# A change to a kernel

A Trainium2 kernel in raw Bass. Each change is traced through the code before it is run; then its result is given, and at the end why.

## The inputs

From the reference program:

~~~python
D_MODEL = 1024
BATCH = 1
SEQ = 512
DEPTH = 1
MIX_WIDTH = D_MODEL
MLSTM_WIDTH = D_MODEL // 2
MLSTM_HEADS = 4
MLSTM_HEAD_DIM = MLSTM_WIDTH // MLSTM_HEADS
CHUNK = 64
CONV_WIDTH = 4
POOL_WIDTH = MIX_WIDTH - MLSTM_WIDTH
POOL_WINDOWS = (2, 4, 8, 16)
POOL_GROUP = POOL_WIDTH // len(POOL_WINDOWS)
N_IN = 4 * MLSTM_WIDTH + 2 * MLSTM_HEADS + POOL_WIDTH
MEM_LEN = 256
XATTN_HEADS = 4
XATTN_HEAD_DIM = D_MODEL // XATTN_HEADS
N_EXPERTS = 16
N_GROUPS = 4
EXPERTS_PER_GROUP = N_EXPERTS // N_GROUPS
TOP_K = 2
D_EXPERT = D_MODEL // 4
MOE_BLOCK = 128
DEEPNORM_ALPHA = (2 * DEPTH) ** 0.25
DEEPNORM_BETA = (8 * DEPTH) ** -0.25
LN_EPS = 1e-5
GRID_W = 64
CTX_LEN = 256
N_MIXERS = 3
HY_ORDER = 2
HY_FILTER_WIDTH = 64
HY_EMB_DIM = 33
HY_INNER_MLPS = 2
HY_DECAY_TARGET = 1e-2
HY_SHORT_DECAY_PCT = 0.3
HY_LONG_DECAY_PCT = 1.5
RW_HEAD_DIM = 64
RW_HEADS = D_MODEL // RW_HEAD_DIM
RW_DECAY_LORA = max(32, int(round(1.8 * D_MODEL ** 0.5 / 32)) * 32)
RW_GN_EPS = 64e-5
def setup_inputs(seed=0):
    out = dict(first_inputs(seed))
    for name, value in second_inputs(seed + 1).items():
        if name != "x":
            out[name + "_2"] = value
    return out
def setup_inputs(seed=0):
    import zlib
    import numpy as np
    out = dict(_drawn_inputs(seed))
    spreads = {}
    factors = {'b_i': 64.0,
     'head_norm_g': 4.231,
     'router_bias': 2.877,
     'ln_moe_b': 2.857,
     'hy_b_in_2': 3.639,
     'hy_conv_b_2': 3.456,
     'hy_f_b1_2': 2.795,
     'hy_f_freq_2': 8.0,
     'hy_b_out_2': 3.732,
     'pool_scale': 3.311}
    for name, (base, spread) in spreads.items():
        noise = np.random.default_rng([zlib.crc32(name.encode()), seed]).standard_normal(out[name].shape)
        drawn = base * np.exp(spread * noise) if base else spread * noise
        out[name] = __import__('jax').numpy.asarray(drawn.astype(out[name].dtype))
    for name, factor in factors.items():
        out[name] = (out[name] * factor).astype(out[name].dtype)
    return out
~~~

## The kernel

This version passes the check below. Parts that the changes do not touch are left out, as marked.

~~~python
from contextlib import ExitStack
import concourse.bass as bass
from concourse import mybir
P = 128
D = 1024
KD = D // P
S = 512
ST = S // P
MEM = 256
HEADS = 4
DH = 128
XDH = 256
NE = 16
NGRP = 4
FE = 256
FF = 2048
EPG = NE // NGRP
BLOCKS = 7
ORDER1 = [0, 1, 3, 4, 2, 6, 7, 5, 9, 10, 8, 11]
CAP = 64
POOLW = (2, 4, 8, 16)
HW = 64
EMB = 33
UNIT = 2048
COLS = UNIT // KD
RING = 12
ALPHA = 2.0 ** 0.25
LN_EPS = 1e-5
MOD_EPS = 1e-6
NEG = -1.0e30
F32 = mybir.dt.float32
ALU = mybir.AluOpType
ACT = mybir.ActivationFunctionType
AX = mybir.AxisListType.X
STREAM = [("in", 10), ("mix", 4), ("xkv", 8), ("xq", 4), ("xo", 4), ("mod", 24), ("hyin", 12), ("hyout", 4)]
BASE = {}
_n = 0
for _name, _units in STREAM:
    BASE[_name] = _n
    _n += _units
UNITS = _n
VECS = [("conv", 32), ("head_g", 4), ("pool_scale", 4), ("ln_mix_g", 8), ("ln_mix_b", 8), ("ln_x_g", 8),
        ("ln_x_b", 8), ("ln_moe_g", 8), ("ln_moe_b", 8), ("mod_b", 48), ("ln_g2", 16), ("ln_b2", 16),
        ("hy_b_in", 24), ("hy_conv_w", 72), ("hy_conv_b", 24), ("hy_f_bias", 16), ("hy_b_out", 8), ("c", 8)]
VAT = {}
_n = 0
for _name, _units in VECS:
    VAT[_name] = _n
    _n += _units
NVEC = _n
TWO_PI = 6.283185307179586
PI_HI = 6.28125
PI_LO = TWO_PI - PI_HI
ROUND = 12582912.0
PI_IN = 3.1415925
class Count:
    def __init__(self, sem):
        self.sem, self.n, self.i, self.per, self.first = sem, 0, None, 0, 0
    def at(self, more=0):
        v = self.n + more
        return v if self.i is None else v + self.i * self.per
    def inc(self, ins, by=1):
        ins.then_inc(self.sem, by)
        self.n += by
    def enter(self, i, per):
        self.i, self.per, self.first = i, per, self.n
    def leave(self, rounds):
        assert self.n - self.first == self.per, (self.n - self.first, self.per)
        self.n, self.i = self.first + self.per * rounds, None
class Banks:
    def __init__(self, psum, banks, filled, emptied):
        self.psum, self.banks = psum, banks
        self.filled, self.emptied = Count(filled), Count(emptied)
    def bank(self, more=0):
        return self.psum[:, self.banks[(self.filled.n + more) % len(self.banks)], :]
def build(nc, ins, out):
    with ExitStack() as ctx:
        def sb(name, shape):
            return ctx.enter_context(nc.sbuf_tensor(name, shape, F32))
        def sem(name):
            return ctx.enter_context(nc.semaphore(name))
        ring = sb("ring", [P, RING, UNIT])
        arena = sb("arena", [P, 6, KD * S])
        psum = ctx.enter_context(nc.psum_tensor("psum", [P, 8, 512], F32))
        ones = sb("ones", [P, P])
        mean_w = sb("mean_w", [P, P])
        ident = sb("ident", [P, P])
        iota = sb("iota", [P, CAP])
        vec = sb("vec", [P, NVEC])
        fvec = sb("fvec", [HW, 4])
        fw1 = sb("fw1", [EMB, HW])
        fw2 = sb("fw2", [HW, 2, HW])
        gbias = sb("gbias", [HEADS, 2])
        wgate = sb("wgate", [P, KD, 8])
        pool16 = sb("pool16", [P, 4, 16])
        router = sb("router", [P, 2, KD, NE])
        rbias = sb("rbias", [P, NE])
        lower = sb("lower", [P, NE, NE])
        csil = sb("csil", [P, KD, 32])
        tri4 = sb("tri4", [NGRP, NGRP])
        gcol = sb("gcol", [NGRP, 8 + BLOCKS + 1])
        block_group = ctx.enter_context(nc.sbuf_tensor("block_group", [1, 8], mybir.dt.int32))
        slot1 = sb("slot1", [P, ST])
        gate_loc = sb("gate_loc", [P, ST, EPG])
        gate_blk = sb("gate_blk", [P, 8, EPG])
        modc = sb("modc", [P, 48])
        modp = sb("modp", [P, 48])
        modg = sb("modg", [P, 8])
        filt_rn = sb("filt_rn", [P, 16])
        acol = sb("acol", [P, ST, HEADS])
        tiny = sb("tiny", [P, 4, 8])
        route = sb("route", [P, 6, ST * NE])
        gates = sb("gates", [P, ST, NE])
        slot = sb("slot", [P, ST, NE + 2])
        aff = sb("aff", [P, ST, NE + 2])
        epsv = sb("epsv", [P, 1])
        def vcol(name, j):
            return vec[:, VAT[name] + j:VAT[name] + j + 1]
        def region(r, at=0, tiles=KD, width=S):
            return arena[:, r, at:at + tiles * width].rearrange("p (k n) -> p k n", k=tiles)
        dft_f = region(0).rearrange("p (a k) n -> p a k n", a=2)
        h_fwd, h_bwd = region(1, 0, ST), region(1, 2048, ST)
        h_even, h_odd = region(2, 0, ST), region(2, 2048, ST)
        k_out = region(3)
        abs_sum = region(4, 0, ST)
        mlp = region(4, 2048, 4)
        abs_tmp = region(4, 3072, 1)[:, 0, :]
        fw3 = arena[0:HW, 5, :]
        x = region(0)
        qk = region(1)
        conv = region(2)
        v_tok, o_gate = region(3, 0, ST), region(3, 2048, ST)
        u_pad = arena[:, 4, 0:528]
        pool_a = arena[:, 4, 528:1056]
        pool_b = arena[:, 4, 1056:1584]
        rows = [arena[0:HEADS, 4, 1584 + 512 * n:2096 + 512 * n] for n in range(4)]
        mixed = region(5)
        decay = region(2, 0, ST)
        hn = region(2, 2048, 4)
        mem_t, k_x = region(3, 0, KD, MEM), region(3, 2048, KD, MEM)
        v_x = region(4, 0, 2, D)
        p_exp = region(4, 2048, 4, MEM)
        p_t = region(4, 3072, 2)
        q_x, o_x = region(5), region(1)
        x_tok = region(1, 0, ST, D)
        place = region(2, 0, ST, D)
        place_t = region(5, 0, BLOCKS + 1, S)
        g_rows = [arena[0:NGRP, 5, 512 * n:512 * n + 512] for n in range(3)]
        y1 = region(3)
        iota_d = arena[:, 4, 0:D]
        silu1 = region(4, 0, 2, FE)
# ... lines 152 to 155 left out
        hid_t = region(4, 3584, 4, P)
        pos = region(5)
        h2 = region(4)
        u_hy = [region(1), region(2), region(3)]
# ... lines 160 to 168 left out
        hid2, silu2 = region(3, 0, 1, FF), region(3, 2048, 1, FF)
        hid2_t = region(4, 0, FF // P, P)
        scat = arena[:, 4, 2048:2560]
        aff_t = arena[0:NE, 4, 2560:3072]
        work_t = arena[0:NE, 4, 3072:3584]
        mask_t = arena[0:NE, 4, 3584:4096]
        hpad = arena[:, 5, 0:2 * (S + 2)].rearrange("p (b n) -> p b n", b=2)
        scratch = sb("scratch", [P, 2, S])
        last_row = scratch[:, 0, :].rearrange("p (k n) -> p k n", k=ST)
        poolw = scratch[:, 1, :].rearrange("p (k n) -> p k n", k=4)
        ln_r = ptmp = scratch
        top8 = sb("top8", [NE, 8])
        in_group4 = route[:, 2, 16:32]
        s_arrived = [sem(f"arrived{r}") for r in range(RING)]
        s_used = sem("units_used")
        s_ma, s_ea = sem("act_filled"), sem("act_emptied")
        s_md, s_ed = sem("dve_filled"), sem("dve_emptied")
        s_const = sem("pool_consts")
        s_vec = sem("vectors_in")
        s_cf = sem("dft_in")
        s_step = sem("dve_step")
        s_astep = sem("act_step")
        s_mlp = sem("mlp_arg")
        s_sin = sem("mlp_sine")
        s_hw = sem("taps_windowed")
        s_eo = sem("taps_even_odd")
        s_kst = sem("filter_stored")
        s_kout = sem("filter_copied")
        s_abs = sem("taps_abs_sum")
        s_csil = sem("c_silu")
        s_mrow = sem("mod_row_read")
        s_mm = sem("mod_columns")
        s_mread = sem("mod_columns_read")
        s_x = sem("x_in")
        s_gb = sem("gate_rows")
        s_gl = sem("gate_ln")
        s_conv = sem("conv_done")
        s_qk = sem("qk_ready")
        s_upad = sem("pool_input")
        s_pool = sem("pool_done")
        s_row = sem("rows_ready")
        s_exp = sem("decay_exp")
        s_tri = sem("decay_masked")
        s_rv = sem("inverse_var")
        s_rstd = sem("rstd")
        s_hn = sem("head_square")
        s_ho = sem("head_out")
        s_den = sem("den_abs")
        s_res = sem("residual_sum")
        s_lnc = sem("ln_centred")
        s_lnq = sem("ln_square")
        s_lnm = sem("ln_scaled")
        s_lno = sem("ln_out")
        s_mem = sem("mem_in")
        s_xs = sem("scores_shifted")
        s_xe = sem("scores_exp")
        s_xp = sem("probs_ready")
        s_pread = sem("probs_read")
        s_em = sem("den_floor")
        s_ohg = sem("gated_onehots")
        s_aff = sem("affinities")
        s_r0 = sem("logits_shifted")
        s_r1 = sem("logits_exp")
        s_gt = sem("group_masks")
        s_blk = sem("block_groups")
        s_start = sem("group_blocks")
        s_sm = sem("place_rows")
        s_pl = sem("places")
        s_iota = sem("iota_ready")
        s_slot = sem("place_columns")
        s_si1 = sem("silu1")
        s_hid = sem("hidden1")
        s_mt, s_et = sem("blk_filled"), sem("blk_emptied")
        s_my, s_ey = sem("out_filled"), sem("out_emptied")
        s_pos = sem("pos_in")
        s_px = sem("pos_added")
        s_hz = sem("hy_pad_zero")
        s_uc = sem("hy_conv")
        s_zt = sem("z_tok_ready")
        s_k = sem("spectrum_product")
        s_z1 = sem("z_next")
        s_ys = sem("hy_out_scaled")
        s_top = sem("top_ready")
        s_oh = sem("onehots")
        s_si2 = sem("silu2")
        s_hid2 = sem("hidden2")
        s_y0 = sem("y2_zero")
        s_g2 = sem("moe2_groups_a")
        s_out = sem("out_stored")
        note = {}
        block = ctx.enter_context(nc.Block())
        @block.sync
        def _(sp):
            used = Count(s_used)
            turn = [0]
            def load(src, dst_shape=None):
                slot_ = turn[0] % RING
                if used.i is not None or turn[0] >= RING:
                    sp.wait_ge(s_used, used.at(1 - RING))
                dst = ring[:, slot_, :]
                if dst_shape is not None:
                    dst = dst_shape(dst)
                sp.dma_start(dst, src).then_inc(s_arrived[slot_], 16)
                used.n += 1
                turn[0] += 1
            small = [(vec[:], ins["vecs"]), (fvec[:], ins["fvecs"]), (fw1[:], ins["fw1"]), (fw2[:], ins["fw2"]),
                     (mlp[0:EMB, 3, :], ins["zfeat"]), (gbias[:], ins["gbias"]), (wgate[:], ins["wgate"]),
                     (poolw, ins["poolw"]), (pool16[:], ins["pool16"]), (last_row, ins["last_row"]),
                     (router[:], ins["router"]), (rbias[:], ins["rbias"].broadcast_to([P, NE])),
                     (tri4[:], ins["tri4"]), (lower[:], ins["lower"].broadcast_to([P, NE, NE])), (fw3, ins["fw3"])]
            for dst, src in small:
                sp.dma_start(dst, src).then_inc(s_vec, 16)
            sp.dma_start(dft_f, ins["dft"][0:2].rearrange("a p (k n) -> p a k n", k=ST)).then_inc(s_cf, 16)
            for half in range(2):
                load(ins["window"][half])
            sp.wait_ge(s_ma, 8 * 4)
            sp.dma_start(x, ins["x"]).then_inc(s_x, 16)
            for u in range(14):
                load(ins["stream"][BASE["in"] + u])
            sp.wait_ge(s_ho, HEADS)
            sp.dma_start(mem_t, ins["mem"]).then_inc(s_mem, 16)
            for u in range(16 + 24):
                load(ins["stream"][BASE["xkv"] + u])
            sp.wait_ge(s_blk, 1)
            with sp.Fori(0, BLOCKS) as i:
                used.enter(i, RING)
                group = sp.value_load(block_group[0:1, bass.ds(i, 1)], min_val=0, max_val=NGRP - 1)
                for j in ORDER1:
                    load(ins["moe1"][group, j])
                used.leave(BLOCKS)
            turn[0] += RING * (BLOCKS - 1)
            for u in range(12):
                load(ins["stream"][BASE["hyin"] + u])
            sp.wait_ge(s_lnc, 2 * KD + 1)
            sp.dma_start(pos, ins["pos"]).then_inc(s_pos, 16)
            for order in range(2):
                for half in range(2):
                    load(ins["dft"][0])
                    load(ins["dft"][1])
                    if order == 0 and half == 0:
                        sp.wait_ge(s_kst, 16 * 4)
                    c = 2 * half + order
                    load(ins["spectra"][c, :, 0:4, :], lambda d: d.rearrange("p (k n) -> p k n", k=4))
                    load(ins["spectra"][c, :, 4:8, :], lambda d: d.rearrange("p (k n) -> p k n", k=4))
                    load(ins["dft"][2])
                    load(ins["dft"][3])
            for u in range(4):
                load(ins["stream"][BASE["hyout"] + u])
            with sp.Fori(0, NE // 2) as i:
                used.enter(i, 48)
                for name in ("w1", "w3"):
                    for k in range(KD):
                        for e in range(2):
                            load(ins[name][2 * i + e, k])
                for k in range(KD):
                    for e in range(2):
                        load(ins["w2"][2 * i + e, k].rearrange("(a p) n -> p a n", a=2),
                             lambda d: d.rearrange("p (a n) -> p a n", a=2))
                used.leave(NE // 2)
            sp.wait_ge(s_lno, 8 * 7)
            sp.dma_start(out, x).then_inc(s_out, 16)
            sp.wait_ge(s_out, 16)
        @block.gpsimd
        def _(pool):
            pool.memset(ones[:], 1.0).then_inc(s_const, 1)
            pool.memset(mean_w[:], 1.0 / D).then_inc(s_const, 1)
            pool.memset(ident[:], 0.0).then_inc(s_const, 1)
            pool.memset(csil[:], 0.0).then_inc(s_const, 1)
            pool.memset(slot[:], -1.0).then_inc(s_const, 1)
            pool.memset(aff[:], 0.0).then_inc(s_const, 1)
            pool.memset(epsv[:], 0.0).then_inc(s_const, 1)
            pool.wait_ge(s_const, 7)
            pool.affine_select(out=ident[:], in_=ident[:], compare_op=ALU.not_equal, fill=1.0, base=0,
                               pattern=[[-1, P]], channel_multiplier=1).then_inc(s_const, 1)
            pool.iota(iota[:], pattern=[[1, CAP]], base=0, channel_multiplier=0,
                      allow_small_or_imprecise_dtypes=True).then_inc(s_const, 1)
            for h in range(HEADS):
                for j in range(ST):
                    pool.wait_ge(s_exp, ST * h + j + 1)
                    blk = decay[:, j, P * j:P * j + P]
                    pool.affine_select(out=blk, in_=blk, compare_op=ALU.is_ge, fill=0.0, base=0,
                                       pattern=[[1, P]], channel_multiplier=-1).then_inc(s_tri, 1)
            pool.wait_ge(s_lnc, KD + 1)
            pool.iota(iota_d, pattern=[[1, D]], base=0, channel_multiplier=0,
                      allow_small_or_imprecise_dtypes=True).then_inc(s_iota, 1)
        @block.tensor
        def _(pe):
            bk_a = Banks(psum, [0, 1, 2, 3], s_ma, s_ea)
            bk_d = Banks(psum, [4, 5, 6, 7], s_md, s_ed)
            unit_no = Count(s_used)
            turn = [0]
            owed = []
            keep = [0]
            def begin(b):
                if b.filled.i is not None or b.filled.n >= len(b.banks):
                    pe.wait_ge(b.emptied.sem, b.filled.at(1 - len(b.banks)))
                return b.bank()
            def mm(o, lhs, rhs, start, stop, ends=None, tr=False):
                if tr:
                    ins_ = pe.transpose(o, lhs, rhs)
                else:
                    ins_ = pe.matmul(o, lhs, rhs, start=start, stop=stop)
                if ends is not None:
                    ends.filled.inc(ins_)
                elif len(owed) > keep[0]:
                    ins_.then_inc(owed.pop(0), 1)
                return ins_
            def read(b, ago=0):
                pe.wait_ge(b.emptied.sem, b.filled.at(-ago))
            def unit():
                slot_ = turn[0] % RING
                turns = turn[0] // RING + 1
                v = 16 * turns if unit_no.i is None else unit_no.i * (16 * unit_no.per // RING) + 16 * turns
                pe.wait_ge(s_arrived[slot_], v)
                turn[0] += 1
                unit_no.n += 1
                return ring[:, slot_, :]
            def used():
                owed.append(s_used)
            def enter(i, rounds, per_units, per_a, per_d):
                unit_no.enter(i, per_units)
                bk_a.filled.enter(i, per_a)
                bk_d.filled.enter(i, per_d)
                return turn[0], rounds
            def leave(entry):
                t0, rounds = entry
                for c_ in (unit_no, bk_a.filled, bk_d.filled):
                    c_.leave(rounds)
                turn[0] = t0 + unit_no.per * rounds
            def project(units, rhs, b, n=S):
                for _u in range(units):
                    w = unit()
                    for j in range(COLS // P):
                        o = begin(b)
                        for k in range(KD):
                            mm(o[:, 0:n], w[:, COLS * k + P * j:COLS * k + P * j + P], rhs[:, k, :],
                               k == 0, k == KD - 1, b if k == KD - 1 else None)
                    used()
            def project_tok(units, lhs, tiles, b):
                for _u in range(units):
                    w = unit()
                    for t in range(tiles):
                        o = begin(b)
                        for k in range(KD):
                            mm(o[:, 0:COLS], lhs[:, k, P * t:P * t + P], w[:, COLS * k:COLS * k + COLS],
                               k == 0, k == KD - 1, b if k == KD - 1 else None)
                    used()
            def to_tokens(src):
                for t in range(ST):
                    for half in range(2):
                        o = begin(bk_a)
                        for n in range(4):
                            mm(o[:, P * n:P * n + P], src[:, 4 * half + n, P * t:P * t + P], ident[:], True, True,
                               bk_a if n == 3 else None, tr=True)
            ln_no = [0]
            def summed(k):
                pe.wait_ge(s_ed, bk_d.filled.n - KD + k + 1)
            def layer_norm(src, sq, ready, tail=lambda: None):
                o = begin(bk_d)
                for k in range(KD):
                    ready(k)
                    mm(o, mean_w[:], src[:, k, :], k == 0, k == KD - 1, bk_d if k == KD - 1 else None)
                tail()
                o = begin(bk_d)
                for k in range(KD):
                    pe.wait_ge(s_lnq, KD * ln_no[0] + k + 1)
                    mm(o, mean_w[:], sq[:, k, :], k == 0, k == KD - 1, bk_d if k == KD - 1 else None)
                ln_no[0] += 1
# ... lines 437 to 447 left out
            for c in range(4):
# ... lines 449 to 457 left out
                if order == 1:
                    used()
                for r in range(8):
                    o = begin(bk_a)
# ... lines 462 to 478 left out
            def modulation(first, last):
                for u in range(first, last + (last == 24)):
                    if u < 24:
# ... lines 482 to 488 left out
                        note["mod", u] = bk_a.filled.n
                        used()
                    if u > 0:
                        pe.wait_ge(s_ea, note["mod", u - 1])
# ... lines 493 to 514 left out
            o = begin(bk_a)
            pe.wait_ge(s_row, 1)
            for t in range(ST):
                mm(o[:, HEADS * t:HEADS * t + HEADS], rows[0][:, P * t:P * t + P], ident[0:HEADS, 0:HEADS],
                   True, True, bk_a if t == ST - 1 else None, tr=True)
            pe.wait_ge(s_row, 2)
            pe.wait_ge(s_em, 1)
            for h in range(HEADS):
                pick = ident[0:HEADS, h:h + 1].broadcast_to([HEADS, P])
                o = begin(bk_a)
                mm(o, pick, rows[2], True, True, bk_a)
                pe.wait_ge(s_qk, KD)
                for j in range(ST):
                    o = begin(bk_d)
                    mm(o[:, P * j:S], qk[:, 4 + h, P * j:P * j + P], qk[:, h, P * j:S], True, True, bk_d)
                den = begin(bk_a)
                note["den", h] = bk_a.filled.n
                e_bc = begin(bk_d)
                mm(e_bc, pick, rows[3], True, True, bk_d)
                read(bk_d, 1)
                for j in range(ST):
                    mm(den[:, P * j:S], ones[:], decay[:, j, P * j:S], j == 0, j == ST - 1,
                       bk_a if j == ST - 1 else None)
                num = begin(bk_d)
                for j in range(ST):
                    mm(num[:, P * j:S], v_tok[:, j, P * h:P * h + P], decay[:, j, P * j:S], j == 0,
                       j == ST - 1, bk_d if j == ST - 1 else None)
                read(bk_d)
                o = begin(bk_d)
                mm(o, ones[:], hn[:, 0, :], True, True, bk_d)
                o = begin(bk_d)
                pe.wait_ge(s_hn, h + 1)
                mm(o, ones[:], hn[:, 1, :], True, True, bk_d)
            pe.wait_ge(s_ho, HEADS)
            project(4, mixed, bk_d)
            def keys_values():
                pe.wait_ge(s_mem, 16)
                project(4, mem_t, bk_a, MEM)
                project_tok(4, mem_t, 2, bk_a)
            layer_norm(region(1), region(2), summed, keys_values)
            pe.wait_ge(s_lno, KD)
            project(4, x, bk_a)
            read(bk_a)
            note["scores"] = bk_d.filled.n
            for h in range(HEADS):
                for t in range(ST):
                    o = begin(bk_d)
                    for i in range(2):
                        mm(o[:, 0:MEM], q_x[:, 2 * h + i, P * t:P * t + P], k_x[:, 2 * h + i, :],
                           i == 0, i == 1, bk_d if i == 1 else None)
                pe.wait_ge(s_xp, ST * (h + 1))
                for m in range(2):
                    o = begin(bk_a)
                    for t in range(ST):
                        mm(o[:, P * t:P * t + P], p_exp[:, t, P * m:P * m + P], ident[:], True, True,
                           bk_a if t == ST - 1 else None, tr=True)
                owed.append(s_pread)
                read(bk_a)
                for i in range(2):
                    o = begin(bk_a)
                    for m in range(2):
                        mm(o, v_x[:, m, P * (2 * h + i):P * (2 * h + i) + P], p_t[:, m, :], m == 0, m == 1,
                           bk_a if m == 1 else None)
            read(bk_a)
            project(4, o_x, bk_d)
            layer_norm(region(2), region(3), summed)
            pe.wait_ge(s_lno, 2 * KD)
            pe.wait_ge(s_csil, 1)
            note["router"] = bk_a.filled.n
            o = begin(bk_a)
            for t in range(ST):
                for k in range(KD):
                    mm(o[:, NE * t:NE * t + NE], x[:, k, P * t:P * t + P], router[:, 0, k, :], k == 0,
                       k == KD - 1, bk_a if t == ST - 1 and k == KD - 1 else None)
            to_tokens(x)
            bk_m = Banks(psum, [7], s_mm, None)
            mod_bank = bk_m.bank()
            bk_a.banks = [0, 1, 2, 3]
            read(bk_d)
            modulation(0, 12)
            o = begin(bk_a)
            pe.wait_ge(s_gt, 1)
            for t in range(ST):
                mm(o[0:NGRP, P * t:P * t + P], in_group4[:, 4 * t:4 * t + 4], ident[:], True, True,
                   bk_a if t == ST - 1 else None, tr=True)
            modulation(12, 16)
            o = begin(bk_a)
            pe.wait_ge(s_start, 1)
            mm(o[0:NGRP, 0:1], tri4[:], gcol[:, 0:1], True, True, bk_a)
            note["start"] = bk_a.filled.n
            modulation(16, 20)
            o = begin(bk_a)
            pe.wait_ge(s_sm, 2)
            for t in range(ST):
                mm(o[:, t:t + 1], g_rows[2][:, P * t:P * t + P], ones[0:NGRP, 0:1], True, True)
            mm(o[0:1, 8:16], ones[0:NGRP, 0:1], gcol[:, 8:16], True, True, bk_a)
            note["places"] = bk_a.filled.n
            modulation(20, 24)
            pe.wait_ge(s_pl, ST)
            o = begin(bk_a)
            for b in range(BLOCKS):
                for t in range(ST):
                    mm(o[:, EPG * b:EPG * b + EPG], place[:, t, P * b:P * b + P], gate_loc[:, t, :], t == 0,
                       t == ST - 1, bk_a if t == ST - 1 and b == BLOCKS - 1 else None)
            for b in range(BLOCKS):
                o = begin(bk_a)
                for t in range(ST):
                    mm(o[:, P * t:P * t + P], place[:, t, P * b:P * b + P], ident[:], True, True,
                       bk_a if t == ST - 1 else None, tr=True)
            read(bk_a)
            bk_t = Banks(psum, [0, 1], s_mt, s_et)
            bk_y = Banks(psum, [2, 3], s_my, s_ey)
            def gather_block(b):
                for n in range(2):
                    o = begin(bk_t)
                    for j in range(4):
                        for t in range(ST):
                            mm(o[:, P * j:P * j + P], x_tok[:, t, 512 * n + P * j:512 * n + P * j + P],
                               place[:, t, bass.ds(P * b, P)], t == 0, t == ST - 1,
                               bk_t if j == 3 and t == ST - 1 else None)
            gather_block(0)
            pe.wait_ge(s_mread, 1)
            assert not owed
            note["moe1_a"], note["moe1_d"] = bk_a.filled.n, bk_d.filled.n
            with pe.Fori(0, BLOCKS) as i:
                entry = enter(i, BLOCKS, RING, 0, 12)
                bk_t.filled.enter(i, 6)
                bk_y.filled.enter(i, 2)
                o_y = [bk_y.bank(n) for n in range(2)]
                def up(e):
                    o = begin(bk_d)
                    for k in range(KD):
                        if k % 4 == 0:
                            w = unit()
                        mm(o, x_blk[:, k, :], w[:, 512 * (k % 4):512 * (k % 4) + 512], k == 0, k == KD - 1,
                           bk_d if k == KD - 1 else None)
                        if k % 4 == 3:
                            used()
                def turned(e):
                    o = begin(bk_t)
                    pe.wait_ge(s_hid, EPG * i + e + 1)
                    for j in range(2):
                        mm(o[:, P * j:P * j + P], hid[:, e % 2, P * j:P * j + P], ident[:], True, True,
                           bk_t if j == 1 else None, tr=True)
                def down(e):
                    w = unit()
                    pe.wait_ge(s_et, bk_t.filled.at())
                    for j in range(2):
                        for n in range(2):
                            last = e == EPG - 1 and j == 1
                            mm(o_y[n], hid_t[:, 2 * (e % 2) + j, :], w[:, D * j + 512 * n:D * j + 512 * n + 512],
                               e == 0 and j == 0, last, bk_y if last else None)
                    used()
                pe.wait_ge(s_et, bk_t.filled.at())
                up(0)
                up(1)
                turned(0)
                down(0)
                up(2)
                turned(1)
                down(1)
                up(3)
                turned(2)
                down(2)
                turned(3)
                down(3)
                gather_block(i + 1)
                pe.wait_ge(s_ey, bk_y.filled.at())
                for n in range(KD):
                    o = begin(bk_d)
                    mm(o, y_blk[:, P * n:P * n + P], place_t[:, i, :], True, True, bk_d)
                assert not owed
                bk_t.filled.leave(BLOCKS)
                bk_y.filled.leave(BLOCKS)
                leave(entry)
            pe.wait_ge(s_et, bk_t.filled.n)
            layer_norm(region(3), region(1), summed)
            layer_norm(x, region(2), lambda k: pe.wait_ge(s_px, k + 1))
            pe.wait_ge(s_lno, 4 * KD)
            note["u_hy"] = bk_a.filled.n
            project(12, h2, bk_a)
            for order in range(2):
                pe.wait_ge(s_uc, 3 * KD)
                if order:
                    pe.wait_ge(s_z1, KD)
                to_tokens(u_hy[0])
                read(bk_a)
                for half in range(2):
                    cos_f, sin_f = [unit().rearrange("p (k n) -> p k n", k=ST) for _ in range(2)]
                    note["k", order, half] = [(turn[0] % RING, 16 * (turn[0] // RING + 1)),
                                              ((turn[0] + 1) % RING, 16 * ((turn[0] + 1) // RING + 1))]
                    for r in range(4):
                        for f in (cos_f, sin_f):
                            o = begin(bk_d)
                            for k in range(ST):
                                mm(o, f[:, k, P * r:P * r + P], z_tok[:, k, 512 * half:512 * half + 512],
                                   k == 0, k == ST - 1, bk_d if k == ST - 1 else None)
                    used()
                    used()
                    unit()
                    unit()
                    pe.wait_ge(s_k, 4 * (2 * order + half + 1))
                    used()
                    used()
                    inv = [unit().rearrange("p (k n) -> p k n", k=4) for _ in range(2)]
                    for n in range(4):
                        o = begin(bk_d)
                        for r in range(8):
                            mm(o, spec[:, r, P * n:P * n + P], inv[r // 4][:, r % 4, :], r == 0, r == 7,
                               bk_d if r == 7 else None)
                    used()
                    used()
            pe.wait_ge(s_z1, 2 * KD)
            note["hyout"] = bk_a.filled.n
            keep[0] = 2
            project(4, u_hy[0], bk_a)
            layer_norm(region(2), region(3), lambda k: pe.wait_ge(s_res, k + 1))
            layer_norm(x, region(3), lambda k: pe.wait_ge(s_lno, 4 * KD + k + 1))
            pe.wait_ge(s_lno, 6 * KD)
            o = begin(bk_d)
            for t in range(ST):
                for k in range(KD):
                    mm(o[:, NE * t:NE * t + NE], h2[:, k, P * t:P * t + P], router[:, 1, k, :], k == 0,
                       k == KD - 1, bk_d if t == ST - 1 and k == KD - 1 else None)
            to_tokens(h2)
            o = begin(bk_a)
            pe.wait_ge(s_aff, 1)
            for t in range(ST):
                mm(o[0:NE, P * t:P * t + P], aff[:, t, 0:NE], ident[:], True, True,
                   bk_a if t == ST - 1 else None, tr=True)
            note["aff_t"] = bk_a.filled.n
            o = begin(bk_d)
            pe.wait_ge(s_top, 1)
            for t in range(ST):
                mm(o[:, NE * t:NE * t + NE], mask_t[:, P * t:P * t + P], ident[0:NE, 0:NE], True, True,
                   bk_d if t == ST - 1 else None, tr=True)
            def gather():
                for n in range(2):
                    o = begin(bk_a)
                    for t in range(ST):
                        mm(o, onehot[:, t, :], h_tok[:, t, 512 * n:512 * n + 512], t == 0, t == ST - 1,
                           bk_a if t == ST - 1 else None)
                for n in range(2):
                    read(bk_a, 1)
                    o = begin(bk_a)
                    for j in range(4):
                        mm(o[:, P * j:P * j + P], x_sel[:, 0, 512 * n + P * j:512 * n + P * j + P], ident[:],
                           True, True, bk_a if j == 3 else None, tr=True)
            pe.wait_ge(s_oh, 1)
            gather()
            assert len(owed) == 2
            keep[0] = 0
            note["moe2_a"], note["moe2_d"] = bk_a.filled.n, bk_d.filled.n
            with pe.Fori(0, NE // 2) as i:
                entry = enter(i, NE // 2, 48, 12, 16)
                read(bk_a)
                for b in (bk_a, bk_d):
# ... lines 772 to 774 left out
                    for k in range(KD):
                        w = [unit(), unit()]
                        for n in range(4):
                            for e in range(2):
                                mm(o[n][CAP * e:CAP * e + CAP, :], x_sel_t[:, k, CAP * e:CAP * e + CAP],
                                   w[e][:, 512 * n:512 * n + 512], k == 0, k == KD - 1,
                                   b if k == KD - 1 and e == 1 else None)
                        used()
                        used()
                pe.wait_ge(s_oh, i + 2)
                gather()
# ... lines 786 to 801 left out
                for k in range(KD):
                    w = [unit(), unit()]
                    for a in range(2):
                        for n in range(2):
                            for e in range(2):
                                mm(o[n][CAP * e:CAP * e + CAP, :], hid2_t[:, 2 * k + a, CAP * e:CAP * e + CAP],
                                   w[e][:, D * a + 512 * n:D * a + 512 * n + 512], k == 0 and a == 0,
                                   k == KD - 1 and a == 1, bk_a if k == KD - 1 and a == 1 and e == 1 else None)
                    used()
                    used()
                read(bk_a)
                for n in range(KD):
                    o = begin(bk_d)
                    mm(o, y_sel[:, 0, P * n:P * n + P], scat, True, True, bk_d)
                assert len(owed) == 2
                leave(entry)
            layer_norm(region(2), region(3), lambda k: pe.wait_ge(s_res, KD + k + 1))
        @block.scalar
        def _(act):
# ... lines 821 to 824 left out
            def take():
                act.wait_ge(s_ma, bk.filled.at(1))
                o = bk.bank()
                bk.filled.n += 1
                return o
            def empty(o, dst, func=ACT.Identity, **more):
                bk.emptied.inc(act.activation(dst, o, func, **more))
            def let_go(o):
                bk.emptied.inc(act.activation(tiny[0:1, 0, 7:8], o[0:1, 0:1], ACT.Copy))
            def layer_norm(cen, sq, gain, shift, dst):
                for k in range(KD):
                    act.wait_ge(s_lnc, KD * ln_no[0] + k + 1)
                    act.activation(sq[:, k, :], cen[:, k, :], ACT.Square).then_inc(s_lnq, 1)
                yield
                rstd(ln_r[:, 1, :], ln_r[:, 0, :])
                for k in range(KD):
                    act.wait_ge(s_lnm, KD * ln_no[0] + k + 1)
                    act.activation(dst[:, k, :], cen[:, k, :], ACT.Identity, bias=shift(k), scale=gain(k))\
                       .then_inc(s_lno, 1)
                ln_no[0] += 1
            def rstd(dst, src):
                inv_var[0] += 1
                act.wait_ge(s_rv, inv_var[0])
                act.activation(dst, src, ACT.Sqrt).then_inc(s_rstd, 1)
            def whole(steps):
                for _ in steps:
                    pass
# ... lines 852 to 858 left out
            for c in range(4):
# ... lines 860 to 863 left out
                act.wait_ge(s_ea, bk.emptied.at())
                act.dma_start(ins["spectra"][c], k_out).then_inc(s_kst, 16)
            act.wait_ge(s_gb, 1)
            step.inc(act.activation(rows[2], rows[2], ACT.Exp, scale=-1.0))
# ... lines 868 to 927 left out
            def rows_of_tokens(dst):
                for t in range(ST):
                    for half in range(2):
                        empty(take(), dst[:, t, 512 * half:512 * half + 512])
            def modulation(first, last):
                for u in range(first, last):
                    if u >= 2:
                        act.wait_ge(s_mrow, u - 1)
                    o = take()
                    empty(o[:, 0:COLS], mod_row[:, u % 2, :])
# ... lines 938 to 949 left out
            o = take()
            empty(o[:, 0:EPG * BLOCKS], gate_blk[:, 0:BLOCKS, :].rearrange("p b j -> p (b j)"))
            for b in range(BLOCKS):
                empty(take(), place_t[:, b, :])
            bk_t = Banks(psum, [0, 1], s_mt, s_et)
            bk_y = Banks(psum, [2, 3], s_my, s_ey)
            def take_from(b):
                act.wait_ge(b.filled.sem, b.filled.at(1))
                o = b.bank()
                b.filled.n += 1
                return o
            def copy_from(b, dst, n=S):
                o = take_from(b)
                b.emptied.inc(act.activation(dst, o[:, 0:n], ACT.Identity))
            def gathered_block():
                for n in range(2):
                    copy_from(bk_t, x_blk[:, 4 * n:4 * n + 4, :].rearrange("p k n -> p (k n)"))
            act.wait_ge(s_pl, ST)
            gathered_block()
            with act.Fori(0, BLOCKS) as i:
                for c_ in (bk_t.filled, bk_t.emptied):
                    c_.enter(i, 6)
                for c_ in (bk_y.filled, bk_y.emptied):
                    c_.enter(i, 2)
                def gate(e):
                    act.wait_ge(s_md, 12 * i + note["moe1_d"] + e + 1)
                    o = psum[:, 4 + (note["moe1_d"] + e) % 4, :]
                    act.activation(silu1[:, e % 2, :], o[:, 0:FE], ACT.Silu).then_inc(s_si1, 1)
                def turned(e):
                    copy_from(bk_t, hid_t[:, 2 * (e % 2):2 * (e % 2) + 2, :].rearrange("p k n -> p (k n)"), 2 * P)
# ... lines 980 to 990 left out
                for c_ in (bk_t.filled, bk_t.emptied, bk_y.filled, bk_y.emptied):
                    c_.leave(BLOCKS)
            whole(layer_norm(region(3), region(1), lambda k: vcol("ln_moe_g", k), lambda k: vcol("ln_moe_b", k), x))
            whole(layer_norm(region(1), region(2), lambda k: modp[:, 8 + k:9 + k], lambda k: modc[:, k:k + 1], h2))
# ... lines 995 to 1012 left out
            def gathered():
                for n in range(2):
                    empty(take(), x_sel[:, 0, 512 * n:512 * n + 512])
                for n in range(2):
                    o = take()
                    empty(o.rearrange("p (k n) -> p k n", k=4), x_sel_t[:, 4 * n:4 * n + 4, :])
            gathered()
            with act.Fori(0, NE // 2) as i:
                bk.filled.enter(i, 12)
                bk.emptied.enter(i, 12)
                for n in range(4):
                    empty(take(), silu2[:, 0, 512 * n:512 * n + 512], ACT.Silu)
# ... lines 1025 to 1034 left out
        def _(dve):
# ... lines 1036 to 1039 left out
            def take():
                dve.wait_ge(s_md, bk.filled.at(1))
                o = bk.bank()
                bk.filled.n += 1
                return o
            def done(ins_):
                bk.emptied.inc(ins_)
            def let_go(o):
                done(dve.tensor_copy(tiny[0:1, 1, 7:8], o[0:1, 0:1]))
            def after_bank():
                dve.wait_ge(s_ed, bk.emptied.at())
            def do(ins_):
                step.inc(ins_)
            def after():
                dve.wait_ge(s_step, step.at())
            def tt(dst, a, b, op):
                return dve.tensor_tensor(dst, a, b, op)
            def ts(dst, a, s1, op0, s2=None, op1=None):
                if op1 is None:
                    return dve.tensor_scalar(dst, a, s1, None, op0)
                return dve.tensor_scalar(dst, a, s1, s2, op0, op1)
            def stt(dst, a, scal, b, op0, op1):
                return dve.scalar_tensor_tensor(out=dst, in0=a, scalar=scal, in1=b, op0=op0, op1=op1)
            def inverse_var(o, dst, scale, eps):
                done(ts(dst, o, scale, ALU.mult, eps, ALU.add))
                after_bank()
                dve.reciprocal(dst, dst).then_inc(s_rv, 1)
                inv_var[0] += 1
                dve.wait_ge(s_rstd, inv_var[0])
            def layer_norm(src, cen, eps=LN_EPS):
                o = take()
                for k in range(KD):
                    tt(cen[:, k, :], src[:, k, :], o, ALU.subtract).then_inc(s_lnc, 1)
                let_go(o)
                inverse_var(take(), ln_r[:, 0, :], 1.0, eps)
                for k in range(KD):
                    tt(cen[:, k, :], cen[:, k, :], ln_r[:, 1, :], ALU.mult).then_inc(s_lnm, 1)
                ln_no[0] += 1
# ... lines 1078 to 1288 left out
            after()
            with dve.Fori(0, BLOCKS) as i:
                bk.filled.enter(i, 12)
                bk.emptied.enter(i, 12)
                for e in range(EPG):
                    o = take()
# ... lines 1295 to 1300 left out
                for n in range(KD):
                    done(tt(y1[:, n, :], take(), y1[:, n, :], ALU.add))
                bk.filled.leave(BLOCKS)
                bk.emptied.leave(BLOCKS)
            after_bank()
            layer_norm(region(3), region(3))
            dve.wait_ge(s_pos, 16)
            for k in range(KD):
                dve.wait_ge(s_lno, 2 * KD + k + 1)
                tt(x[:, k, :], x[:, k, :], pos[:, k, :], ALU.add).then_inc(s_px, 1)
            dve.wait_ge(s_px, KD)
            dve.memset(hpad, 0.0).then_inc(s_hz, 1)
# ... lines 1313 to 1415 left out
            def one_hot(first, gated):
                for t in range(ST):
                    for e in range(2):
                        place = slot[:, t, bass.ds(first + e, 1)]
                        at = slice(CAP * e, CAP * e + CAP)
                        if gated:
                            ins_ = ts(onehot_g[:, t, at], iota[:], place, ALU.is_equal,
                                      aff[:, t, bass.ds(first + e, 1)], ALU.mult)
                        else:
                            ins_ = ts(onehot[:, t, at], iota[:], place, ALU.is_equal)
                        if t == ST - 1 and e == 1:
                            ins_.then_inc(s_ohg if gated else s_oh, 1)
            one_hot(0, False)
            with dve.Fori(0, NE // 2) as i:
                bk.filled.enter(i, 16)
                bk.emptied.enter(i, 16)
                dve.wait_ge(s_ma, 12 * i + note["moe2_a"] + 1)
                one_hot(2 * i + 2, False)
# ... lines 1434 to 1452 left out
def _constants():
# ... lines 1454 to 1480 left out
    def emb(p):
        a = p.astype(f32)[:, None] * omega[None, :]
        return np.concatenate([np.sin(a), np.cos(a)], -1)
    pos = np.concatenate([emb(t // 64), emb(t % 64)], -1)
    pool16 = np.stack([1.0 / np.minimum(np.arange(1, 17), w) for w in POOLW])
    lower = (np.arange(NE)[None, :] < np.arange(NE)[:, None])
    return {
        "dft": np.stack(dft), "last_row": last.reshape(ST, P, P).transpose(1, 0, 2), "zfeat": z.T,
        "window": window, "pos": pos.T.reshape(KD, P, S).transpose(1, 0, 2),
        "tri4": np.triu(np.ones((NGRP, NGRP)), 1),
        "pool16": np.broadcast_to(pool16, (P, 4, 16)), "lower": lower[None],
# ... lines 1492 to 1494 left out
    def slabs(w):
        n = w.shape[1] // COLS
        return w.reshape(KD, P, n, COLS).transpose(2, 1, 0, 3).reshape(n, P, UNIT)
    def cols(v):
        v = v.reshape(-1, P)
        return v.T
# ... lines 1501 to 1536 left out
def kernel(**inputs):
# ... lines 1538 to 1544 left out
    ins = {name[3:]: nc.dram_tensor(name, v.shape, F32, kind="ExternalInput").ap() for name, v in arrays.items()}
    ins["spectra"] = nc.dram_tensor("in_spectra", (4, P, 8, 512), F32, kind="Internal").ap()
    out = nc.dram_tensor("out", (P, KD, S), F32, kind="ExternalOutput").ap()
    build(nc, ins, out)
    r = run_bass_kernel_spmd(nc, [arrays], core_ids=[0])
    got = r.results[0]["out"]
    return got.transpose(2, 1, 0).reshape(1, S, D)
~~~

## The check

Each version is built for the chip and then run in the instruction-level simulator with its race detector on. The run must end, and the outputs must be finite and agree with the reference within bounds. A version can fail by a data race, a semaphore race, a deadlock, NaN or inf, wrong values, a read of memory that it has not written, or a refusal by the build. The simulator fills memory that was never written with NaN and refuses most reads of bytes that still belong to an earlier tile. The race detector takes semaphore waits and drains, with what follows from them, as order. Queue order serves between TensorE's matmuls and transposes, except in the row-tile case below; on another engine it does not order a compute instruction's write after an earlier compute instruction's read, whatever the distance. It also counts as data races, when nothing orders them, two engines on one PSUM bank and 32-partition quadrant, reads included; two matmuls from different row tiles of one tiling mode into one bank and quadrant; and two Pool instructions in which different Q7 cores both read or both write the same 16 partitions, the cores being counted from each operand's start partition. A wait on an engine's compute instruction covers its earlier compute instructions. Most reads of SBUF or PSUM bytes last written under another tensor's name are refused, padding included.

## Change 1, to the kernel above

~~~diff
--- before.py
+++ after.py
@@ -23,7 +23,7 @@
 EMB = 33
 UNIT = 2048
 COLS = UNIT // KD
-RING = 12
+RING = 6
 ALPHA = 2.0 ** 0.25
 LN_EPS = 1e-5
 MOD_EPS = 1e-6
@@ -291,12 +291,12 @@
                 load(ins["stream"][BASE["xkv"] + u])
             sp.wait_ge(s_blk, 1)
             with sp.Fori(0, BLOCKS) as i:
-                used.enter(i, RING)
+                used.enter(i, 12)
                 group = sp.value_load(block_group[0:1, bass.ds(i, 1)], min_val=0, max_val=NGRP - 1)
                 for j in ORDER1:
                     load(ins["moe1"][group, j])
                 used.leave(BLOCKS)
-            turn[0] += RING * (BLOCKS - 1)
+            turn[0] += 12 * (BLOCKS - 1)
             for u in range(12):
                 load(ins["stream"][BASE["hyin"] + u])
             sp.wait_ge(s_lnc, 2 * KD + 1)
@@ -637,7 +637,7 @@
             assert not owed
             note["moe1_a"], note["moe1_d"] = bk_a.filled.n, bk_d.filled.n
             with pe.Fori(0, BLOCKS) as i:
-                entry = enter(i, BLOCKS, RING, 0, 12)
+                entry = enter(i, BLOCKS, 12, 0, 12)
                 bk_t.filled.enter(i, 6)
                 bk_y.filled.enter(i, 2)
                 o_y = [bk_y.bank(n) for n in range(2)]
~~~

### Trace

1. The diff, in order.
 - `RING = 12` becomes 6. This touches `ring` [128, RING, 2048], the `s_arrived` list, the loader's `turn[0] % RING` and `used.at(1 - RING)`, and PE's `unit()`.
 - In sync's first Fori, `used.enter(i, RING)` becomes `used.enter(i, 12)`.
 - After that loop, the step of `turn[0]` becomes `12 * (BLOCKS - 1)`.
 - PE's `enter(i, BLOCKS, RING, 0, 12)` becomes `enter(i, BLOCKS, 12, 0, 12)`.

2. Loader window. Load number n (from 0) waits `s_used >= n + 1 - 6 = n - 5`, formerly n - 11. Loads 0 to 5 skip the wait through `turn[0] >= RING`. Load 6 waits for 1 and lands in slot 0, whose unit 0 is then released. The window units are loads 0 and 1. Their first consumer is partly left out; the printed `if order == 1: used()` releases them. SBUF shrinks by 48 KiB per partition, so space is no concern.

3. Do slots and arrival counts agree in the loops? The first loop starts at 2 + 14 + 40 = 56, slot 56 % 6 = 2, on both sides. PE waits `i * (16*12//6) + 16*(56//6 + 1)` = 32i + 160: 160 for trip 0, 256 for trip 3, 352 for trip 6. Slot 2 has had 9 loads before load 56, so the tenth load brings 160, and each trip adds two loads per slot, 32. This matches. `ORDER1` has 12 entries, so `leave` asserts 12 == 12 and n ends at 56 + 84 = 140. The loader's turn is 68 + 72 = 140, and PE's `t0 + per*rounds` gives 140. The second loop has per = 48, 16*48//6 = 128 and 48 % 6 = 0, consistent as well.

4. Does PE ever hold more than six units? In the spectrum block, `cos_f` and `sin_f` sit in `owed` with no matmul before the `s_k` wait. Two spectra units and two `inv` units join them, which is exactly six. The second `inv` load needs everything before `cos_f` released, and the `to_tokens` transposes (half 0) or the cos/sin matmuls (half 1) popped those. It fits with nothing to spare. In the second MoE loop two owed units plus two in `w` make four. In the first, `up` and `down` each take one unit at a time. PE's own holdings are therefore not the problem.

5. The loader queue is in program order, so a small DMA behind a blocked load waits too. Each such place needs its own test.
 - `wait_ge(s_ma, 8 * 4)` and the x DMA follow only loads 0 and 1; no slot wait precedes them.
 - `mem` follows load 15, which needs 10 used. Units 2 to 11 are the "in" projections, which precede the heads and do not read `mem_t`. It closes.
 - `wait_ge(s_blk, 1)` follows load 55, which needs 50 used, meaning mod units 0 to 17. PE reaches them in `modulation(16, 20)`. The waits before it, `s_gt` and `s_start`, concern DVE routing; printed lines show no dependence of these on later loads. `s_blk`'s producer is left out.

6. The next such DMA is `pos`. The loader runs `for u in range(12): load(... BASE["hyin"] + u)`, then `wait_ge(s_lnc, 2 * KD + 1)`, then the `pos` DMA. The hyin loads are n = 140 to 151. Load 140 waits for 135, load 145 for 140, load 146 for 141. Can `s_used` reach 141 before `pos` is issued?

7. PE's `assert not owed` at the end of each block trip means 140 releases when the first MoE ends. Release 141 belongs to hyin unit 0, whose `used()` sits in `project(12, h2, bk_a)`. In program order PE first runs `layer_norm(x, region(2), lambda k: pe.wait_ge(s_px, k + 1))`. `s_px` rises only in DVE's `tt(x..., pos...).then_inc(s_px, 1)`, behind `dve.wait_ge(s_pos, 16)`. `s_pos` rises only with the `pos` DMA, which stands behind loads 146 to 151 on sync.

8. The cycle is complete: sync waits for `s_used >= 141`, PE for `s_px >= 1`, DVE for `s_pos >= 16`, and that DMA is unissued. No other increment of `s_pos` is printed, and the layer norms between carry no unit release. With a ring of 12, load 151 needed only 151 - 11 = 140, exactly what PE had released, so the old depth just covered the twelve hyin units. No schedule escapes the new cycle.

9. Remaining place: `s_kst` before the first spectra loads comes later in the stream and is fed by filter stores made at the start, so it adds nothing.

10. Weighing. Slot arithmetic stays consistent, so no race or stale read appears before this point in the printed lines. The forecast is a hang after the first MoE loop: sync stuck on hyin load 146, with the `pos` DMA behind it.

Verdict before the run: it deadlocks (chance of passing: 2 in 100).

### Result

The version deadlocked.

~~~text
DeadlockException: Deadlock detected!
simulate(): machine quiescent with 49 timeline(s) still parked — deadlock:
  core 0 I-2709: parked on SemWait { wait: SyncWait { sync_type: semaphore, id: 171, ant_name: Some("pos_added"), wait_mode: sem_ge_imm, wait_value: Some(1), wait_reg: None }, receive_overhead_ns: 29 }
  core 0 I-310: parked on SemWait { wait: SyncWait { sync_type: semaphore, id: 106, ant_name: Some("units_used"), wait_mode: sem_ge_imm, wait_value: Some(141), wait_reg: None }, receive_overhead_ns: 0 }
  core 0 I-4660: parked on SemWait { wait: SyncWait { sync_type: semaphore, id: 143, ant_name: Some("ln_centred"), wait_mode: sem_ge_imm, wait_value: Some(25), wait_reg: None }, receive_overhead_ns: 8 }
[cut]
~~~

## Trying a fix

Steps 6 to 8 found it: `units_used` 141 is sync at hyin load 146, `pos_added` 1 is PE's norm, and `ln_centred` 25 is ScalarE's fourth norm. The message is cut. The `pos` DMA must precede load 146 in sync's order; moving its wait and DMA keeps six slots.

~~~diff
--- before.py
+++ after.py
@@ -298,8 +298,8 @@
                 used.leave(BLOCKS)
             turn[0] += 12 * (BLOCKS - 1)
+            sp.wait_ge(s_lnc, 2 * KD + 1)
+            sp.dma_start(pos, ins["pos"]).then_inc(s_pos, 16)
             for u in range(12):
                 load(ins["stream"][BASE["hyin"] + u])
-            sp.wait_ge(s_lnc, 2 * KD + 1)
-            sp.dma_start(pos, ins["pos"]).then_inc(s_pos, 16)
             for order in range(2):
                 for half in range(2):
~~~

`s_lnc` reaches 17 in the norm after the first MoE, which needs no hyin unit, so `pos` is issued and the fourth norm can finish. The same wait still protects region 5. Slot turns and totals do not change. The spectrum block fits exactly six units, and the second MoE's two owed units are released before load 184 is needed. Left-out ring consumers, such as the filter and spectrum products, remain the main risk. Chance of passing: 89 in 100.

The patched version passed the check.

The run confirms that the cycle is gone with six slots; it was not run on a chip. The patch cures the deadlock but orders more than needed: hyin loads 140 to 145, needing at most 140 releases, now wait for `s_lnc` too, losing their prefetch ahead of the third norm. "must precede load 146" holds only while sync issues `pos`. "ScalarE's fourth norm" is likely: it rests partly on left-out calls. No other printed place needs mending.

## Why change 1 failed

The rule comes from the code's waits: a semaphore cycle that no engine can leave. A chip would hang too (not run). In the original kernel load 151 needed 151 - 11 = 140 releases, exactly what PE has given when the first MoE loop ends, so the depth of 12 protected this order. The threshold of 17 on `s_lnc` is met by the third norm, which needs no hyin unit, so the guard before `pos` overwrites region 5 can stand ahead of the loads.

The trace in hindsight. The forecast was right, and by the true cause. Steps 6 to 8 decided it.

Recounted, these hold: in step 3 slot 56 % 6 = 2, waits 160, 256 and 352, and turn 140 on both sides; in step 4 exactly six units held in the spectrum block.

Step 2's release of the window units and step 5's view of `s_gt`, `s_start` and `s_blk` rested on left-out lines. The stall at 141 shows that the run got past those places. The patched version, also with six slots, settles the tight fit of step 4 for the simulator.

To carry over. When a prefetch ring is made shallower, take each other DMA on the loader's queue, compute the release count that the last load before it needs, and check that the consumer can reach that count without the data of that DMA.
